# A change to a kernel

A Trainium2 kernel in raw Bass. Each change is traced through the code before it is run; then its result is given, and at the end why.

## The inputs

From the reference program:

~~~python
D_MODEL = 1024
BATCH = 1
SEQ = 512
DEPTH = 1
GRID_W = 64
CTX_LEN = 256
D_MIX = D_MODEL
GLA_WIDTH = D_MIX // 2
POOL_WIDTH = D_MIX - GLA_WIDTH
GLA_HEADS = 4
GLA_DV = GLA_WIDTH // GLA_HEADS
GLA_DK = GLA_DV // 2
GLA_QK = GLA_HEADS * GLA_DK
GATE_RANK = 16
GATE_NORMALIZER = 16.0
GLA_CHUNK = 64
POOL_GROUPS = 4
POOL_GC = POOL_WIDTH // POOL_GROUPS
POOL_WINDOWS = (2, 4, 8, 16)
N_EXPERTS = 32
TOP_K = 4
D_FF = D_MODEL
SWIGLU_LIMIT = 7.0
SWIGLU_ALPHA = 1.702
EXPERT_BLOCK = 128
N_MOD = 6
EPS = 1e-6
D_IN = 2 * GLA_QK + 2 * GLA_WIDTH + 2 * GATE_RANK + POOL_WIDTH
SPLIT_POINTS = (GLA_QK, 2 * GLA_QK, 2 * GLA_QK + GLA_WIDTH, 2 * GLA_QK + 2 * GLA_WIDTH,
                2 * GLA_QK + 2 * GLA_WIDTH + GATE_RANK, 2 * GLA_QK + 2 * GLA_WIDTH + 2 * GATE_RANK)
CHUNK = 64
D_MIX_2 = D_MODEL
N_GROUPS = 4
GW = D_MIX_2 // N_GROUPS
HEAD_DIM = 64
N_HEADS_GROUP = GW // HEAD_DIM
ATTN_LEFT_CHUNKS = 8
N_BAND = ATTN_LEFT_CHUNKS + 1
REL_CLIP = 256
NEG_INF = -1e30
def setup_inputs(seed=0):
    out = dict(first_inputs(seed))
    for name, value in second_inputs(seed + 1).items():
        if name != "x":
            out[name + "_2"] = value
    return out
def setup_inputs(seed=0):
    import zlib
    import numpy as np
    out = dict(_drawn_inputs(seed))
    spreads = {}
    factors = {'norm_mix_w': 3.553,
     'gla_norm_w': 6.421,
     'b_router': 20.713,
     'b_gu': 33.716,
     'b_down': 39.03,
     'attn_rel_bias_2': 2.909,
     'rwkv_w2_2': 4.448,
     'rwkv_a0_2': 2.799,
     'rwkv_ln_b_2': 5.35,
     'lru_ba_2': 64.0,
     'lru_bx_2': 41.637,
     'norm_mlp_w': 8.0}
    for name, (base, spread) in spreads.items():
        noise = np.random.default_rng([zlib.crc32(name.encode()), seed]).standard_normal(out[name].shape)
        drawn = base * np.exp(spread * noise) if base else spread * noise
        out[name] = __import__('jax').numpy.asarray(drawn.astype(out[name].dtype))
    for name, factor in factors.items():
        out[name] = (out[name] * factor).astype(out[name].dtype)
    return out
~~~

## The kernel

This version passes the check below. Parts that the changes do not touch are left out, as marked.

~~~python
from contextlib import ExitStack
import numpy as np
import concourse.bass as bass
from concourse import mybir
F32 = mybir.dt.float32
I32 = mybir.dt.int32
U32 = mybir.dt.uint32
BF16 = mybir.dt.bfloat16
F16 = mybir.dt.float16
ALU = mybir.AluOpType
ACT = mybir.ActivationFunctionType
AX_X = mybir.AxisListType.X
P = 128
D = 1024
KD = D // P
T = 512
TT = T // P
# ... lines 18 to 20 left out
CH = 64
# ... lines 22 to 36 left out
SLOTS = 6
# ... lines 38 to 42 left out
class Weights:
    def __init__(self, nc, top, k, a):
        self.buf = k.W
        self.jobs = []
        self.first = {}
# ... lines 48 to 64 left out
        self.slot = [home(n) for n in range(len(self.jobs))]
        self.loaded = [top.enter_context(nc.semaphore(f"weights_loaded_{s}")) for s in range(SLOTS)]
        self.used = top.enter_context(nc.semaphore("weights_used"))
    def tile(self, n):
        kk, w = self.jobs[n][1]
        s = self.slot[n]
        return self.buf[:, s * SLOT:s * SLOT + kk * w].rearrange("p (k n) -> p k n", k=kk)
# ... lines 72 to 86 left out
class Kit:
# ... lines 88 to 91 left out
    def semaphore(self, name):
        self.count += 1
        self.taken.append(self.nc.alloc_semaphore(name=f"{name}_{self.count}"))
# ... lines 95 to 103 left out
    def link(ins):
        count[0] += 1
        ins.then_inc(sem, 1)
        eng.wait_ge(sem, count[0])
    return link
def scratch(k, slot, offset, *dims):
    lo = slot * SLOT + offset
    v = k.W[:, lo:lo + int(np.prod(dims))]
    if len(dims) == 1:
        return v
    names = "abcd"[:len(dims)]
    return v.rearrange(f"p ({' '.join(names)}) -> p {' '.join(names)}", **dict(zip(names, dims)))
PROJ_POOL, PROJ_K, PROJ_Q, PROJ_V, PROJ_G, PROJ_END = 0, 4, 8, 10, 16, 20
STATE_TILES = (4, 5, 0, 3, 1, 2)
ADA_COLUMNS = (0, 2, 1, 3, 6, 7, 8, 9, 4, 5, 10, 11)
ADA_HOME = (0, 1, 2, 3) + (0,) * 8
ADA_TURN = (1, 1, 1, 1) + tuple(range(2, 10))
NO_ROW = 4 * T * 4
POOL_STEPS = sum(5 + 2 * (q + 1) for q in range(4))
def phase_first(nc, k, a, moe, ex):
    ps = k.ps
    with ExitStack() as st:
        sem = lambda n: k.semaphore(n)
        sb = lambda n, s, d=F32: st.enter_context(nc.sbuf_tensor(n, s, d))
        slot = [scratch(k, s, 0, KD, 512) for s in range(3)] + [scratch(k, 3, 2048, KD, 512)]
# ... lines 129 to 156 left out
        junk, rows, rows2, brows = late[:, 0:D], late[0:2 * KD, D:D + P], late[:, D + P:D + 2 * P], late[0:48, D + 2 * P:D + 3 * P]
        bcol, bg = sb("b_ada_cols", [P, 48]), k.high[:, 3584:4096]
        sig, narrow = sb("sigmoid_c", [P, 2 * KD]), moe.parts[:, 512:768].rearrange("p (k n) -> p k n", k=KD)
# ... lines 160 to 166 left out
        hot = late[:, 1024:1536].rearrange("p (i q e) -> p i q e", i=TT, q=TOPK)
# ... lines 168 to 172 left out
        br, base, shw, before = sb("b_router_sb", [P, E_]), sb("logit_base", [P, E_]), sb("shift_w", [P, E_]), sb("M_before", [P, 2, E_])
        selc = sb("sel_cols", [96, E_])
        r_ms, r_rt = sb("r_ms", [P, TT]), sb("r_rt", [P, TT])
        vals, idx, idxf = sb("vals", [P, TT, 8]), sb("idx", [P, TT, 8], U32), sb("idxf", [P, TT, 8])
        gaps, destf = moe.weights, sb("destf", [P, TT * TOPK])
        nb, nbi = sb("nb", [P, E_]), sb("nb_int", [P, E_], I32)
# ... lines 179 to 185 stand in the diff
        x_in = [sem(f"x_in_{i}") for i in range(NT)]
        res_in = sem("residual_in")
# ... lines 188 to 194 left out
        tr, kdone, u, sdone, sc, masked, summed = (sem(n) for n in ("kd_tr", "kd_done", "u", "s_done", "scores", "masked", "a_sum"))
# ... lines 196 to 205 left out
        gate = lambda t: ADA_COLUMNS[t] // 2 in (2, 5)
# ... lines 207 to 220 left out
        jobs = [(lambda kk, m=m: w_pool_in[:, kk, tile(m)], lambda kk: hT[:, kk, 0:T], T) for m in range(4)]
# ... lines 222 to 457 left out
        def _(pe):
# ... lines 459 to 468 left out
            def spread(t):
# ... lines 470 to 754 left out
        def _(dve):
# ... lines 756 to 1051 left out
            spread = lambda t, n: t.rearrange("p (j o) -> p j o", o=1).to_broadcast([P, t.shape[1], n])
            link(dve.tensor_tensor(lo_rows, iota[:, 0:SUB].rearrange("p (o l) -> p o l", o=1).to_broadcast([P, TT * TOPK, SUB]), spread(dlof[:], SUB), ALU.is_equal))
            dve.tensor_tensor(lo_rows, lo_rows, spread(y_of[:], SUB), ALU.mult).then_inc(lod, 1)
            for js in (slice(0, 8), slice(8, 16)):
# ... lines 1056 to 1063 stand in the diff
def constants():
    s, t = np.arange(P)[:, None], np.arange(P)[None, :]
    same = (s // CH) == (t // CH)
    upper = s < t
    ones64 = same.astype(np.float32) / CH
# ... lines 1069 to 1071 left out
    for q in range(4):
        wd = 2 << q
        lo, hi = wd // 2, wd - 1 - wd // 2
        cnt = lambda n: np.minimum(np.arange(n) + hi + 1, n) - np.maximum(np.arange(n) - lo, 0)
        inv[0, q] = (1.0 / (cnt(8)[:, None] * cnt(64)[None, :]).astype(np.float32)).reshape(T)
    return {
# ... lines 1078 to 1081 left out
        "const_ones64": ones64,
        "const_hg_masks": np.stack([(s // (2 * l) == u // (2 * l)) & (s % (2 * l) < l) & (u % (2 * l) >= l) for l in (1, 2, 4, 8, 16, 32)], 1).astype(np.int32),
        "const_solve_masks": np.stack([(s // (2 * l) == u // (2 * l)) & (s % (2 * l) < l) & (u % (2 * l) >= l) for l in (1, 2, 4, 8, 16, 32)], 1).astype(np.float32),
# ... lines 1085 to 1090 stand in the diff
        "const_sel": (np.arange(96)[:, None] % E_ == np.arange(E_)[None, :]).astype(np.float32),
    }
def program(nc, a, out):
    k = Kit(nc)
    with ExitStack() as top:
        gsb = lambda n, s, d=F32: top.enter_context(nc.sbuf_tensor(n, s, d))
        k.W = gsb("W", [P, SLOTS * SLOT])
        k.ps = [top.enter_context(nc.psum_tensor(f"ps{i}", [P, 512], F32)) for i in range(8)]
        k.ident = gsb("ident", [P, P])
# ... lines 1100 to 1105 left out
        k.y = nc.dram_tensor("moe_y", (NO_ROW + P, D // 4), F32).ap()
        with ExitStack() as moe:
            sb = lambda n, s, d=F32: moe.enter_context(nc.sbuf_tensor(n, s, d))
            k.high = sb("W_high", [P, HIGH_CHUNKS * CHUNK])
            m = Names()
# ... lines 1111 to 1117 stand in the diff
            m.sel = m.parts[0:96, 3 * D // 2:].bitcast(BF16)
            m.no_row = sb("no_row", [P, 2])
            m.x_rows, m.y_rows = sb("x_rows", [P, 256]), sb("y_rows", [P, 256])
            m.idx4, m.y_idx = sb("slot_rows", [P, MAX_SUBS + 2], I32), sb("slot_results", [P, MAX_SUBS + 2], I32)
            ex = Experts(nc, k, a)
# ... lines 1123 to 1129 left out
E_ = 32
TOPK = 4
SUB = 32
MAX_SUBS = 128
GU_CHUNKS = 8
CHUNKS = GU_CHUNKS + 4
CHUNK = 2048
FIRST_LAG = 2
HOMES = [("W", c) for c in (0, 1, 8, 10)] + [("H", 0), ("H", 1), ("T", 0), ("T", 1)] + [("W", c) for c in (11, 6, 7, 2, 3, 4, 5)] + [("H", 3), ("H", 4), ("H", 5), ("W", 9), ("H", 2), ("R", 0), ("R", 1)]
MOE_SLOTS = len(HOMES)
BY_PE = 2
ADDS = TOPK - BY_PE + 2
EARLY_COLS = (128, 256)
HIGH_CHUNKS = 6
class Experts:
    def __init__(self, nc, k, a):
        self.mem = {"W": k.W, "H": k.high, "T": k.turned, "R": k.h[:].rearrange("p a b -> p (a b)")}
# ... lines 1147 to 1149 left out
    def view(self, n):
        mem, c = HOMES[n % MOE_SLOTS]
# ... lines 1152 to 1160 left out
def phase_moe(nc, k, a, w, m, ex, hT_all):
    ps = k.ps
    with ExitStack() as st:
        sem = lambda n: k.semaphore(n)
        sb = lambda n, s, d=F32: st.enter_context(nc.sbuf_tensor(n, s, d))
# ... lines 1166 to 1168 left out
        gate, sig, up, hid = (sb(n, [P, 256]) for n in ("gate", "sig", "up", "hidden"))
        hT = sb("hidden_turned", [P, KD, SUB])
        yb, g4 = m.y_rows, sb("gate_quarters", [P, 256])
        xs_2, hT_2, yb_2 = sb("x_modulated_2", [P, KD, SUB]), sb("hidden_turned_2", [P, KD, SUB]), k.gate_rows[:, 1, 0:256]
        idx_set, x_in, x_turn, x_scaled, x_ready = (sem(n) for n in ("idx_set", "x_rows_in", "x_turn", "x_scaled", "x_ready"))
        gu_done, gated, upd, sigd, prod, hid_ready, h_ready = (sem(n) for n in ("gu_done", "gated", "up_done", "sig_done", "prod", "hid_ready", "h_ready"))
        gathers, scatters = sem("gathers"), sem("scatters")
# ... lines 1176 to 1182 stand in the diff
        ex.read = [sem(f"chunk_read_{c}") for c in range(CHUNKS)]
        combine = Combine(nc, k, st, w, m, hT_all, hid, (gate, up, sig))
        block = st.enter_context(nc.Block())
        gu_bank, down_bank, gu_bank_2, down_bank_2 = ps[0], ps[1], ps[2], ps[3]
        LAST = E_ - 1
        def quarter(v, j):
            return v.rearrange("p s (c j m) -> p s c j m", c=4, j=4)[:, :, :, j, :]
        gu_out = lambda j, bank=gu_bank: bank[SUB * j:SUB * (j + 1), :].rearrange("p (s c m) -> p s c m", s=2, c=4)
        def total(eng):
# ... lines 1192 to 1201 stand in the diff
                for n in range(e * CHUNKS + MOE_SLOTS, min((e + 1) * CHUNKS + MOE_SLOTS, E_ * CHUNKS)):
                    sp.wait_ge(ex.read[(n - MOE_SLOTS) % CHUNKS], subs)
                    ex.load(sp, n)
                if e == E_ - 1:
# ... lines 1206 to 1216 stand in the diff
            def gather(out, column, landed):
                pool.indirect_dma_start(out, None, m.xn, bass.IndirectOffsetOnAxis(ap=column, axis=0), bounds_check=4 * T - 1, oob_is_err=False).then_inc(landed, 16)
            def next_gather(u, ahead):
                before = u + (ahead - 1)
                pool.wait_ge(x_in, before * 16)
                pool.wait_ge(x_turn, u + ahead)
                pool.tensor_copy(rows_idx[:], m.idx4[:, bass.ds(u + ahead, 1)]).then_inc(idx_set, 1)
                pool.wait_ge(idx_set, before)
                pool.sem_inc(gathers, 1)
                gather(xg[:], rows_idx[:, 0:1], x_in)
            def scatter(u, held=yb[:]):
                pool.wait_ge(y_out, u * 16 + 16)
                pool.tensor_copy(to_idx[:, 0:1], m.y_idx[:, bass.ds(u, 1)]).then_inc(to_set, 1)
                pool.wait_ge(to_set, u + 1)
                pool.wait_ge(y_ready, u + 2)
                pool.sem_inc(scatters, 1)
                pool.indirect_dma_start(m.y, bass.IndirectOffsetOnAxis(ap=to_idx[:, 0:1], axis=0), held, None, bounds_check=NO_ROW - 1, oob_is_err=False).then_inc(y_out, 16)
            def scatter_pair(u):
                pool.wait_ge(y_out, u * 16 + 16)
                pool.tensor_copy(to_idx[:], m.y_idx[:, bass.ds(u, 2)]).then_inc(to_set, 2)
                for part, held in enumerate((yb[:], yb_2)):
                    pool.wait_ge(to_set, u + 1)
                    pool.wait_ge(y_ready, u + (part + 2))
                    pool.sem_inc(scatters, 1)
# ... lines 1241 to 1247 stand in the diff
            end = total(pool)
            with pool.Fori(0, start, 2) as i:
                u = pool.snap(i)
                next_gather(u, 2)
                next_gather(u, 3)
                scatter_pair(u)
            next_gather(start, 2)
            with pool.Fori(start, last_but_one) as i:
                u = pool.snap(i)
                next_gather(u, 3)
                scatter(u)
            next_gather(first, 1)
            scatter(last_but_one)
            scatter(pool.value_load(m.table[0:1, E_ + 1:E_ + 2], min_val=2 * LAST - 1, max_val=MAX_SUBS - 3))
# ... lines 1262 to 1269 stand in the diff
        @block.tensor
        def _(pe):
            def gate_up(e, u, fresh):
# ... lines 1273 to 1275 left out
                for kk in range(KD):
                    n = e * CHUNKS + kk
                    if fresh:
                        ex.wait(pe, n)
                    for j in range(4):
                        last = pe.matmul(gu_out(j), xs[:, kk, :], quarter(ex.view(n), j), start=kk == 0, stop=False)
                    last.then_inc(ex.read[kk], 1)
# ... lines 1283 to 1321 left out
            def down_pair(e, u, lag):
                pe.wait_ge(y_ready, u + 1)
                sel = m.sel[:, e * SUB:(e + 1) * SUB]
                for step in range(GU_CHUNKS // 2 + lag):
                    for rows, bank, ready, c in ((hT, down_bank, 1, step), (hT_2, down_bank_2, 2, step - lag)):
                        if 0 <= c < GU_CHUNKS // 2:
# ... lines 1328 to 1330 left out
                            if ready == 1:
                                ex.wait(pe, n)
                            for kk in (2 * c, 2 * c + 1):
                                for j in range(4):
                                    last = pe.matmul(bank[SUB * j:SUB * (j + 1), 0:256], rows[:, kk, :],
                                                     ex.view(n)[:, kk % 2, j * 256:(j + 1) * 256], start=kk == 0, stop=False)
                            last.then_inc(ex.read[GU_CHUNKS + c], 1)
                            if kk == KD - 1:
# ... lines 1339 to 1344 stand in the diff
                if e in (0, LAST):
                    if e:
                        down(e - 1, lo - 1, False)
                    with pe.Fori(lo if e else 0, hi, 2) as i:
                        u = pe.snap(i)
# ... lines 1350 to 1356 stand in the diff
                    down(e - 1, lo - 1, False)
                with pe.Fori(lo + 1, hi) as i:
# ... lines 1359 to 1362 left out
        def _(act):
            def sigmoid(u):
# ... lines 1365 to 1376 stand in the diff
            wide = lambda i: k.modc[:, i, :, 0].rearrange("p (q o) -> p q o", o=1).to_broadcast([P, KD, SUB])
            def place_x(u, rows=xs, landed=None, held=xg):
# ... lines 1379 to 1386 left out
                dve.tensor_tensor(rows[:], xmul[:], wide(2), ALU.add).then_inc(x_ready, 1)
            dve.sem_inc(gated, 1)
            dve.sem_inc(upd, 1)
            for j in range(4):
                r = slice(SUB * j, SUB * (j + 1))
                dve.tensor_copy(g4[r, :], k.gate_rows[r, 1, 256 * j:256 * (j + 1)]).then_inc(g4_ready, 1)
            dve.wait_ge(g4_ready, 4)
            dve.tensor_reduce(share[:], m.weights[:], AX_X, ALU.add).then_inc(shares, 1)
            dve.wait_ge(shares, 1)
# ... lines 1396 to 1401 stand in the diff
                dve.tensor_scalar(up[:], gu_bank[:, 256:512], SWIGLU_LIMIT, -SWIGLU_LIMIT, ALU.min, ALU.max).then_inc(upd, 1)
                place_x(u + 1)
                dve.wait_ge(upd, u + 2)
                dve.wait_ge(gated, u + 2)
                dve.scalar_tensor_tensor(out=up[:], in0=up[:], scalar=1.0, in1=gate[:], op0=ALU.add, op1=ALU.mult).then_inc(prod, 1)
                dve.wait_ge(prod, u + 1)
                dve.wait_ge(sigd, u + 1)
                dve.tensor_tensor(hid[:].rearrange("p (c k x) -> p c x k", c=4, k=2), by_row(up), by_row(sig), ALU.mult).then_inc(hid_ready, 1)
# ... lines 1410 to 1412 left out
                dve.wait_ge(y_ready, u + 1)
                dve.transpose(hT[:].rearrange("p k t -> p (k t)"), hid[:]).then_inc(h_ready, 1)
            def result(u):
                dve.wait_ge(y_out, u * 16 + 16)
                dve.wait_ge(down_done, u + 1)
                dve.tensor_tensor(yb[:], down_bank[:, 0:256], g4[:], ALU.mult).then_inc(y_ready, 1)
# ... lines 1419 to 1431 left out
            def results(u):
                dve.wait_ge(y_out, u * 16 + 16)
                dve.wait_ge(down_done, u + 1)
                dve.tensor_tensor(yb[:], down_bank[:, 0:256], g4[:], ALU.mult).then_inc(y_ready, 1)
                dve.wait_ge(down_done, u + 2)
                dve.tensor_tensor(yb_2, down_bank_2[:, 0:256], g4[:], ALU.mult).then_inc(y_ready, 1)
            place_x(0, landed=x_first, held=yb)
            start = dve.value_load(m.table[0:1, 1:2], min_val=2, max_val=MAX_SUBS - 2)
            with dve.Fori(0, start, 2) as i:
# ... lines 1441 to 1445 left out
                results(u)
            sub_block(start, False)
            first = dve.value_load(m.table[0:1, LAST:LAST + 1], min_val=2 * LAST, max_val=MAX_SUBS - 2)
            with dve.Fori(start + 1, first) as i:
# ... lines 1450 to 1497 stand in the diff
    def keep(self, i):
        return self.k.h[:, i, :], self.gained[:, i, :], self.root[:, i, 0:1]
    def vector(self, dve):
        k, m, hT = self.k, self.m, self.hT
        ps, root, VR = k.ps, self.root, VEC["norm_mix_pre_2"]
        def add(i, q):
            dve.wait_ge(self.got[i][q], 16)
            if q > BY_PE:
# ... lines 1506 to 1512 stand in the diff
                half = k.h[:, i, 512 * s:512 * s + 512]
                dve.wait_ge(self.summed, 2 * i + s + 1)
                dve.tensor_tensor(half, ps[2 * i + s][:], half, ALU.add).then_inc(self.added, 1)
        def scales(i):
# ... lines 1517 to 1521 left out
            dve.tensor_scalar(self.diag[:, i % 2, :], k.ident[:], root[:, i, 1:2], None, ALU.mult).then_inc(self.diags, 1)
        def gain(i):
            dve.wait_ge(self.added, ADDS * (i + 1))
# ... lines 1525 to 1539 left out
    def gpsimd(self, pool):
        ms, root, eps_v = self.ms, self.root, self.eps_v
        link = linker(pool, self.vch)
        for i in range(TT):
# ... lines 1544 to 1546 left out
            pool.tensor_scalar(root[:, i, 1:2], ms[:, i, 1:2], 1.0 / D, eps_v[:, i:i + 1], ALU.mult, ALU.add).then_inc(self.means, 1)
            if i < TT - 1:
                continue
            pool.wait_ge(self.rec, i + 1)
            pool.wait_ge(self.sq, 2 * i + 2)
# ... lines 1552 to 1567 stand in the diff
                for kk in range(4):
                    last = pe.matmul(ps[2 * i + s][:, tile(kk)], self.gained[:, i, tile(4 * s + kk)], self.diag[:, i % 2, :], start=True, stop=True)
                last.then_inc(self.tr, 1)
        sums(0)
        sums(1)
        sums(2)
        def project(j, col):
            if j == 0:
                pe.wait_ge(self.ev_a, 4)
                self.w.wait(pe, first)
            for kk in range(KD):
                pe.matmul(ps[j][:, 0:T // 2], self.w.tile(first)[:, kk, col:col + P], self.hT[:, kk, 0:T // 2], start=kk == 0, stop=kk == KD - 1)
        first = self.w.first["in2"]
        turn(0)
        sums(3)
        turn(1)
        turn(2)
# ... lines 1585 to 1591 stand in the diff
            act.wait_ge(self.added, ADDS * (i + 1))
            act.activation(self.junk, k.h[:, i, :], ACT.Square, accum_out=ms[:, i, 0:1]).then_inc(self.sq, 1)
            act.wait_ge(self.sq, 2 * i + 1)
            act.wait_ge(self.gains, i + 1)
            act.activation(self.junk, self.gained[:, i, :], ACT.Square, accum_out=ms[:, i, 1:2]).then_inc(self.sq, 1)
            act.wait_ge(self.sq, 2 * i + 2)
        def roots(i):
            act.wait_ge(self.means, i + 1)
            act.activation(root[:, i, :], root[:, i, :], ACT.Sqrt).then_inc(self.sd, 1)
        def turned(i, s):
            act.wait_ge(self.tr, 2 * i + s + 1)
            for kk in range(4 * s, 4 * s + 4):
                last = act.activation(hT[:, kk, tile(i)], ps[2 * i + s][:, tile(kk % 4)], ACT.Copy, scale=k.vec[:, VR + kk:VR + kk + 1])
            last.then_inc(self.ev_a, 1)
        def keep(i):
            out, gained, scale = self.keep(i)
            act.wait_ge(self.rec, i + 1)
            act.activation(out, gained, ACT.Copy, scale=scale).then_inc(self.kept, 1)
        def route(i):
            for q in range(BY_PE):
# ... lines 1612 to 1617 stand in the diff
        roots(0)
        for i in range(1, TT - 1):
            squares(i)
            turned(i - 1, 0)
            roots(i)
            turned(i - 1, 1)
            keep(i - 1)
        squares(TT - 1)
        roots(TT - 1)
        turned(TT - 2, 0)
        keep(TT - 2)
        turned(TT - 1, 0)
        act.wait_ge(self.kept, TT - 1)
        act.wait_ge(self.ev_a, 2 * TT - 2)
# ... lines 1632 to 1639 left out
class Mix:
    def __init__(self, nc, k, stack, room, mixT, hT):
        sb = lambda n, s, d=F32: stack.enter_context(nc.sbuf_tensor(n, s, d))
        at = KD * T
# ... lines 1644 to 1646 left out
        self.lo = room[:, at + 20 * T:at + 21 * T]
# ... lines 1648 to 1653 left out
        W = lambda slot, i: scratch(k, slot, 1024 * i, 2, T)
        M = [mixT[:, 2 * i:2 * i + 2, :] for i in range(4)]
        G = [k.gate_rows[:, i, :].rearrange("p (m t) -> p m t", m=2) for i in range(2)]
        X = [W(2, i) for i in range(4)]
# ... lines 1658 to 1675 left out
        self.LT, self.TT, self.Lak, self.T = (pairs(W(5, i)) for i in range(4))
# ... lines 1677 to 1688 left out
def phase_mix_first(nc, k, a, w, hT, x):
    ps = k.ps
    L = w.first["in2"]
    jobs = []
    def feat(tile, col, dst):
        jobs.append((L + tile, lambda kk: w.tile(L + tile)[:, kk, col:col + P], lambda kk: hT[:, kk, :], T, dst))
    def tok(tile, col, dst):
        for i in range(TT):
            jobs.append((L + tile, lambda kk, i=i: hT[:, kk, i * P:(i + 1) * P], lambda kk: w.tile(L + tile)[:, kk, col:col + 256], 256, dst[:, i, :]))
# ... lines 1698 to 1711 left out
    with ExitStack() as st:
        sem = lambda n: k.semaphore(n)
        sb = lambda n, s, d=F32: st.enter_context(nc.sbuf_tensor(n, s, d))
# ... lines 1715 to 1938 left out
        def _(dve):
# ... lines 1940 to 2068 left out
            def place(j):
                for par in range(2):
                    dve.wait_ge(lev, 2 * j + par + 1)
                    src = ps[4 + 2 * (j % 2) + par][:].rearrange("p (q t) -> p q t", t=CH)
                    if j == 0:
                        dve.tensor_tensor(par_heads(x.A, par), src, x.eye[:, :].rearrange("p (o t) -> p o t", o=1).to_broadcast([P, 8, CH]), ALU.mult).then_inc(cp, 1)
                    else:
                        dve.copy_predicated(par_heads(x.A, par), masks[:, j - 1:j, :].to_broadcast([P, 8, CH]), src).then_inc(cp, 1)
# ... lines 2077 to 2104 left out
def phase_mix_second(nc, k, a, w, x, hT, room, hid):
    ps = k.ps
    LV = 6
    O2 = w.first["out2"]
    with ExitStack() as st:
        sem = lambda n: k.semaphore(n)
        sb = lambda n, s, d=F32: st.enter_context(nc.sbuf_tensor(n, s, d))
# ... lines 2112 to 2126 left out
        up = Up(nc, k, w, st, hT, hid, out2)
# ... lines 2128 to 2167 left out
        def _(pe):
# ... lines 2169 to 2277 left out
            for c in range(2):
                for i in range(TT):
                    n = 2 * i + c
                    for h in range(4):
                        rows, col = halfs[h % 2], (h // 2) * 256 + i * CH
# ... lines 2283 to 2588 left out
class PostNorm:
    def __init__(self, nc, k, st, tag, wrow, room):
        sem = lambda n: k.semaphore(n + tag)
        sb = lambda n, s, d=F32: st.enter_context(nc.sbuf_tensor(n + tag, s, d))
# ... lines 2593 to 2595 left out
        self.w_in, self.sq, self.vch, self.summed, self.sd, self.done = (sem(n) for n in ("post_w_in", "post_sq", "post_vch", "post_sum", "post_sd", "post_done"))
    def sync(self, sp):
        sp.dma_start(self.w.rearrange("p a b -> p (a b)"), self.wrow.rearrange("(o d) -> o d", o=1).to_broadcast([P, D])).then_inc(self.w_in, 16)
    def scalar(self, act, i, mm):
        for s in range(2):
            act.wait_ge(mm, 2 * i + s + 1)
            act.activation(self.junk, self.k.ps[2 * i + s][:], ACT.Square, accum_out=self.ms[:, i, s:s + 1]).then_inc(self.sq, 1)
            act.wait_ge(self.sq, 2 * i + s + 1)
        act.wait_ge(self.summed, i + 1)
        act.activation(self.rt[:, i:i + 1], self.rt[:, i:i + 1], ACT.Sqrt, scale=1.0 / D).then_inc(self.sd, 1)
# ... lines 2606 to 2621 left out
class Out2:
    EARLY = (2, 3, 6, 7, 0, 1)
    LATE = (4, 5)
    def __init__(self, nc, k, a, w, st, mixT, hT, room):
        sem = lambda n: k.semaphore(n)
        sb = lambda n, s, d=F32: st.enter_context(nc.sbuf_tensor(n, s, d))
# ... lines 2628 to 2645 left out
    def end(self, pe, i, half):
# ... lines 2647 to 2649 left out
    def tensor(self, pe, up):
        self.end(pe, 0, 0)
        self.end(pe, 0, 1)
        self.end(pe, 1, 0)
        self.end(pe, 1, 1)
        for i in (2, 3):
            for half in range(2):
                self.begin(pe, i, half)
                self.end(pe, i, half)
                if i == 2:
                    self.turn(pe, half)
                else:
                    pe.wait_ge(self.mm, 2 * i + half + 1)
                    pe.sem_inc(self.w.used, 1)
        self.turn(pe, 2)
        up.begin(pe)
        self.turn(pe, 3)
    def scalar(self, act):
        for i in range(TT):
            self.post.scalar(act, i, self.mm)
            for s in range(2):
                act.wait_ge(self.post.done, 2 * i + s + 1)
                act.activation(self.junk[:, 0:512], self.k.h[:, i, s * 512:(s + 1) * 512], ACT.Square, accum_out=self.ms[:, i, s:s + 1]).then_inc(self.hsq, 1)
                act.wait_ge(self.hsq, 2 * i + s + 1)
            act.wait_ge(self.hsum, i + 1)
            act.activation(self.rt[:, i:i + 1], self.rt[:, i:i + 1], ACT.Sqrt, scale=1.0 / D).then_inc(self.hroot, 1)
# ... lines 2676 to 2701 left out
class Up:
    UNITS = 16
    ORDER = (1, 2, 5, 6, 7, 3, 4)
# ... lines 2705 to 2707 left out
    def __init__(self, nc, k, w, st, hT, hid, out2):
        sem = lambda n: k.semaphore(n)
        sb = lambda n, s, d=F32: st.enter_context(nc.sbuf_tensor(n, s, d))
# ... lines 2711 to 2714 left out
        self.lo, self.hi = lo, hi = slice(0, 256), slice(256, 512)
# ... lines 2716 to 2745 left out
    def tensor(self, pe):
        for n in range(self.UNITS):
            j = n // 2
            if n >= 2:
                if n % 2 == 0:
                    self.w.wait(pe, self.L + j)
                pe.wait_ge(self.mixed, self.at_sum(n - 2, "c21"))
                self.multiply(pe, n, 1)
                self.multiply(pe, n, 2)
            for p in (5, 6, 7, 3, 4):
                if n == 0 and p >= 4:
                    pe.wait_ge(self.tform, {5: 1, 6: 2, 7: 3, 4: 4}[p])
                if n % 2 == 0 and p != 4:
                    pe.wait_ge(self.sform, 4 * j + {5: 1, 6: 2, 7: 3, 3: 4}[p])
                self.multiply(pe, n, p)
            if n % 2 == 1:
                pe.wait_ge(self.product, 7 * n + 7)
                pe.sem_inc(self.w.used, 1)
    def scalar(self, act):
        for n in range(self.UNITS):
            act.wait_ge(self.product, self.written(n, 1))
            if n >= 2:
                act.wait_ge(self.sqd, self.at_block(n - 2, "c21"))
            act.activation(self.U[:, n % 2, 0, :], self.bank(n, 1), ACT.Copy).then_inc(self.kept, 1)
# ... lines 2770 to 2784 left out
    def vector(self, dve):
        lo, hi = self.lo, self.hi
# ... lines 2787 to 2821 left out
def phase_mlp_down(nc, k, a, w, hid, hT, out):
    ps = k.ps
    L = w.first["mlp2"]
    STEPS = 2 * DOWN_CHUNKS
    FIRST = (1, 2, 5, 6, 7, 3, 4)
    LAST = (1, 2, 6, 5, 3, 7, 4)
    FORMED = {5: 2, 6: 4, 7: 6, 3: 7, 4: 8}
    BANK = ({1: 0, 2: 1, 3: 2, 4: 3, 5: 4, 6: 5, 7: 6}, {1: 7, 2: 0, 5: 1, 6: 5, 7: 2, 3: 4, 4: 6})
    with ExitStack() as st:
        sem = lambda n: k.semaphore(n)
        sb = lambda n, s, d=F32: st.enter_context(nc.sbuf_tensor(n, s, d))
# ... lines 2833 to 2840 left out
        sq, summed, root, recd, scaled, added = (sem(n) for n in ("post_sq", "post_sum", "post_root", "post_rec", "post_scaled", "post_added"))
# ... lines 2842 to 2846 left out
        def left(s):
            i, c = divmod(s, DOWN_CHUNKS)
            lo, hi = slice(2 * c, 2 * c + 2), slice(16 + 2 * c, 18 + 2 * c)
# ... lines 2850 to 2993 left out
def build(nc, inputs):
# ... lines 2995 to 3005 left out
    out = nc.dram_tensor("out_0", (1, T, D), F32, kind="ExternalOutput").ap()
    program(nc, a, out)
    return arrays
# ... lines 3009 to 3014 stand in the diff
~~~

## The check

Each version is built for the chip and then run in the instruction-level simulator with its race detector on. The run must end, and the outputs must be finite and agree with the reference within bounds. A version can fail by a data race, a semaphore race, a deadlock, NaN or inf, wrong values, a read of memory that it has not written, or a refusal by the build. The simulator fills memory that was never written with NaN and refuses most reads of bytes that still belong to an earlier tile. The race detector takes semaphore waits and drains, with what follows from them, as order. Queue order serves between TensorE's matmuls and transposes, except in the row-tile case below; on another engine it does not order a compute instruction's write after an earlier compute instruction's read, whatever the distance. It also counts as data races, when nothing orders them, two engines on one PSUM bank and 32-partition quadrant, reads included; two matmuls from different row tiles of one tiling mode into one bank and quadrant; and two Pool instructions in which different Q7 cores both read or both write the same 16 partitions, the cores being counted from each operand's start partition. A wait on an engine's compute instruction covers its earlier compute instructions. Most reads of SBUF or PSUM bytes last written under another tensor's name are refused, padding included.

## Change 1, to the kernel above

~~~diff
--- before.py
+++ after.py
@@ -179,7 +179,7 @@
         dest_i = sb("dest", [P, TT * TOPK], I32)
         dlo, dhi = (sb(n, [P, TT * TOPK], I32) for n in ("dest_lo", "dest_hi"))
         dlof, dhif = (sb(n, [P, TT * TOPK]) for n in ("dest_lo_f", "dest_hi_f"))
-        tabf, one_row = sb("tabf", [P, E_ + 3]), sb("one_row", [P, E_])
+        tabf, one_row = sb("tabf", [P, E_ + 4]), sb("one_row", [P, E_])
         c_in, vec_in, vec_in_2, gk_in, const_in, r_in, v_in, inv_in, bg_in = (sem(n) for n in (
             "c_in", "vec_in", "vec_in_2", "w_gk_in", "const_in", "w_r_in", "w_v_in", "pool_inv_in", "b_gate_in"))
         slot_in, pool_in = [sem(f"slot_in_{s}") for s in range(4)], [sem(f"w_pool_in_{p}") for p in range(4)]
@@ -1056,8 +1056,10 @@
                 dve.tensor_tensor(hi_hot[:, js, :], iota[:].rearrange("p (o n) -> p o n", o=1).to_broadcast([P, 8, MAX_SUBS]), spread(dhif[:, js], MAX_SUBS), ALU.is_equal).then_inc(hid, 1)
             dve.tensor_tensor(gaps[:], vals[:, :, 0:TOPK], vals[:, :, 0:1].to_broadcast([P, TT, TOPK]), ALU.subtract).then_inc(gapd, 1)
             dve.tensor_scalar(tabf[:, E_ + 1:E_ + 2], tabf[:, E_ - 1:E_], -1.0, None, ALU.add)
-            link(dve.tensor_scalar(tabf[:, E_ + 2:E_ + 3], tabf[:, E_ - 1:E_], -2.0, None, ALU.add))
+            dve.tensor_scalar(tabf[:, E_ + 2:E_ + 3], tabf[:, E_ - 1:E_], -2.0, None, ALU.add)
+            link(dve.tensor_scalar(tabf[:, E_ + 3:E_ + 4], tabf[:, E_:E_ + 1], -2.0, None, ALU.add))
             dve.tensor_copy(moe.table[:], tabf[0:1, :]).then_inc(tab, 1)
+            dve.tensor_copy(moe.hot_last[:], hot[:, :, :, E_ - 1])
             dve.wait_ge(slot_mm, 1)
             link(dve.tensor_scalar(moe.y_idx[:, 0:MAX_SUBS], ps[2][:, 0:MAX_SUBS], moe.no_row[:, 0:1], None, ALU.add))
             dve.tensor_scalar(moe.idx4[:, 0:MAX_SUBS], moe.y_idx[:, 0:MAX_SUBS], NO_ROW + 4 * T - 1, None, ALU.bitwise_and).then_inc(idx_ready, 1)
@@ -1085,6 +1087,7 @@
         "const_eye64": (s == u).astype(np.float32),
         "const_tri64": np.stack([s < u, s <= u], 1).astype(np.float32),
         "const_upper": upper.astype(np.float32),
+        "const_token_row": np.arange(T, dtype=np.float32)[None, :],
         "const_iota": np.arange(MAX_SUBS, dtype=np.float32)[None, :],
         "const_result_rows": (4.0 * (np.arange(P)[:, None, None] + P * np.arange(TT)[None, :, None]) + 4 * T * np.arange(TOPK) - NO_ROW).astype(np.float32).reshape(P, TT * TOPK),
         "const_no_row": np.stack([NO_ROW + np.arange(P) // SUB, 4 * (np.arange(P) % SUB)], 1).astype(np.float32),
@@ -1111,7 +1114,8 @@
             m.xn = nc.dram_tensor("moe_xn", (T * 4, 256), F32).ap()
             m.y = k.y
             m.h = nc.dram_tensor("moe_h", (T, D), F32).ap()
-            m.table = sb("sub_table", [1, E_ + 3], I32)
+            m.table = sb("sub_table", [1, E_ + 4], I32)
+            m.hot_last = sb("chose_last", [P, TT, TOPK])
             m.weights = sb("route_w", [P, TT, TOPK])
             m.parts = sb("bias_and_sel", [P, 3 * D // 2 + E_ * SUB // 2])
             m.bias = m.parts[0:96, 0:3 * D // 2].bitcast(BF16)
@@ -1176,7 +1180,9 @@
         down_done, y_ready, y_out, g4_ready = (sem(n) for n in ("down_done", "y_ready", "y_rows_out", "gate_quarters"))
         to_idx = sb("to_idx", [P, 2], I32)
         to_set = sem("to_idx_set")
-        w_one = sb("first_signal", [1, 1])
+        own, own_idx, own_tok = sb("last_slots", [P, 2, T]), sb("last_results", [P, 2], I32), sb("last_tokens", [P, 4])
+        own_i, own_w = sb("last_tokens_i", [P, 2], I32), sb("last_weights", [P, TT])
+        own_set, own_row, own_diag, own_mm, own_done, y_zero = (sem(n) for n in ("last_set", "token_row_in", "last_diagonals", "last_spread", "last_ready", "zero_rows_out"))
         x_first = sem("first_x_rows_in")
         share, shares = sb("exp_sums", [P, TT]), sem("route_shares")
         gain_in = sem("final_gain_in")
@@ -1192,10 +1198,11 @@
             return eng.value_load(m.table[0:1, E_:E_ + 1], min_val=2 * E_, max_val=MAX_SUBS - 2)
         @block.sync
         def _(sp):
-            first_in = w.first["in2"]
             sp.wait_ge(x_first, 16)
             for n in range(18, MOE_SLOTS):
                 ex.load(sp, n)
+            all_but_last = sp.value_load(m.table[0:1, E_ + 3:E_ + 4], min_val=2 * LAST, max_val=MAX_SUBS - 4)
+            sp.dma_start(own[:, 1, :], a["const_token_row"].to_broadcast([P, T])).then_inc(own_row, 16)
             sp.dma_start(k.gate_rows[:, 0, :], a["final_norm_w"].rearrange("(o d) -> o d", o=1).to_broadcast([P, D])).then_inc(gain_in, 16)
             for e in range(E_):
                 subs = sp.value_load(m.table[0:1, e + 1:e + 2], min_val=2 * e + 2, max_val=MAX_SUBS - 2)
@@ -1206,11 +1213,10 @@
                     for p in (MOE_SLOTS - 2, MOE_SLOTS - 1):
                         last = max(q for q in range(E_ * CHUNKS) if q % MOE_SLOTS == p)
                         sp.wait_ge(ex.read[last % CHUNKS], subs)
-                    combine.load_h(sp)
-                    sp.dma_start(w.tile(first_in), w.jobs[first_in][0]).then_inc(w.loaded[w.slot[first_in]], 16)
             sp.wait_ge(gain_in, 16)
-            end = total(sp)
-            sp.wait_ge(y_out, end * 16 + 16)
+            sp.wait_ge(y_zero, 16)
+            sp.wait_ge(y_out, all_but_last * 16 + 16)
+            sp.wait_ge(ex.read[4], subs)
             combine.sync(sp)
         @block.gpsimd
         def _(pool):
@@ -1241,7 +1247,9 @@
                     pool.indirect_dma_start(m.y, bass.IndirectOffsetOnAxis(ap=to_idx[:, part:part + 1], axis=0), held, None, bounds_check=NO_ROW - 1, oob_is_err=False).then_inc(y_out, 16)
             gather(yb[:], m.idx4[:, 0:1], x_first)
             gather(xg[:], m.idx4[:, 1:2], x_in)
-            pool.dma_start(w_one[:], a["const_no_row"][0:1, 0:1]).then_inc(y_out, 16)
+            pool.wait_ge(own_set, 3)
+            pool.indirect_dma_start(m.y, bass.IndirectOffsetOnAxis(ap=own_idx[:, 0:1], axis=0), sig[:], None, bounds_check=NO_ROW - 1, oob_is_err=False).then_inc(y_out, 16)
+            pool.indirect_dma_start(m.y, bass.IndirectOffsetOnAxis(ap=own_idx[:, 1:2], axis=0), sig[:], None, bounds_check=NO_ROW - 1, oob_is_err=False).then_inc(y_zero, 16)
             start = pool.value_load(m.table[0:1, 1:2], min_val=2, max_val=T // SUB)
             first = pool.value_load(m.table[0:1, LAST:LAST + 1], min_val=2 * LAST, max_val=MAX_SUBS - 2)
             last_but_one = pool.value_load(m.table[0:1, E_ + 2:E_ + 3], min_val=2 * LAST - 2, max_val=MAX_SUBS - 4)
@@ -1262,8 +1270,8 @@
             with pool.Fori(first, end, 2) as i:
                 u = pool.snap(i)
                 next_gather(u, 2)
+                next_gather(u, 3)
                 scatter_pair(u)
-                next_gather(u, 3)
             pool.wait_ge(x_in, end * 16 + 16)
             pool.sem_inc(gathers, 1)
             combine.gpsimd(pool)
@@ -1339,6 +1347,10 @@
                                 for j in range(4):
                                     last = pe.matmul(bank[SUB * j:SUB * (j + 1), 0:256], sel, m.bias[:, 2 * D + j * 256:2 * D + (j + 1) * 256], start=False, stop=True)
                                 last.then_inc(down_done, 1)
+            pe.wait_ge(own_diag, 5)
+            for i in range(TT):
+                spread = pe.matmul(ps[4][:, i * P:(i + 1) * P], gate[:, 0:P], own[:, 0, i * P:(i + 1) * P], start=True, stop=True)
+            spread.then_inc(own_mm, 1)
             for e in range(E_):
                 lo = pe.value_load(m.table[0:1, e:e + 1], min_val=2 * e, max_val=MAX_SUBS - 2)
                 hi = pe.value_load(m.table[0:1, e + 1:e + 2], min_val=2 * e + 2, max_val=MAX_SUBS - 2)
@@ -1350,7 +1362,8 @@
                         gate_up_pair(e, u, 0 if e else FIRST_LAG)
                         down_pair(e, u, 2 if e else 4)
                     if e:
-                        combine.tensor(pe)
+                        pe.wait_ge(own_done, 2)
+                        combine.tensor(pe, own, y_ready, hi)
                     continue
                 gate_up(e, lo, True)
                 if e > 1:
@@ -1365,12 +1378,15 @@
                 act.wait_ge(gated, u + 2)
                 act.activation(sig[:], gate[:], ACT.Sigmoid, scale=1.702).then_inc(sigd, 1)
             act.sem_inc(y_ready, 1)
+            act.wait_ge(y_out, 16)
+            act.wait_ge(y_zero, 16)
             end = total(act)
             with act.Fori(0, end) as i:
                 sigmoid(act.snap(i))
             act.wait_ge(hid_ready, end)
             act.wait_ge(shares, 3)
-            combine.scalar(act)
+            act.wait_ge(own_done, 4)
+            combine.scalar(act, (yb, yb_2), y_ready, end)
         @block.vector
         def _(dve):
             by_row = lambda t: t[:].rearrange("p (c x k) -> p c x k", c=4, k=2)
@@ -1396,6 +1412,26 @@
             dve.reciprocal(share[:], share[:]).then_inc(shares, 1)
             dve.wait_ge(shares, 2)
             dve.tensor_tensor(m.weights[:], m.weights[:], share[:].rearrange("p (i o) -> p i o", o=1).to_broadcast([P, TT, TOPK]), ALU.mult).then_inc(shares, 1)
+            dve.wait_ge(shares, 3)
+            dve.memset(sig[:], 0.0).then_inc(own_set, 1)
+            last_pair = dve.value_load(m.table[0:1, E_ + 3:E_ + 4], min_val=2 * LAST, max_val=MAX_SUBS - 4)
+            dve.tensor_copy(own_idx[:], m.y_idx[:, bass.ds(last_pair, 2)]).then_inc(own_set, 1)
+            dve.wait_ge(own_set, 2)
+            dve.tensor_scalar(m.y_idx[:, bass.ds(last_pair, 2)], own_idx[:], NO_ROW, None, ALU.bitwise_or).then_inc(own_set, 1)
+            own_wq = up[:, 0:TT * TOPK].rearrange("p (i q) -> p i q", q=TOPK)
+            dve.tensor_tensor(own_wq, m.hot_last[:], m.weights[:], ALU.mult).then_inc(shares, 1)
+            dve.wait_ge(shares, 4)
+            dve.tensor_reduce(own_w[:], own_wq, AX_X, ALU.add).then_inc(shares, 1)
+            dve.memset(gate[:, 0:P], 1.0).then_inc(own_diag, 1)
+            dve.wait_ge(shares, 5)
+            for i in range(TT):
+                dve.tensor_scalar(own[:, 0, i * P:(i + 1) * P], k.ident[:], own_w[:, i:i + 1], None, ALU.mult).then_inc(own_diag, 1)
+            dve.tensor_scalar(own_i[:], own_idx[:], 4 * T - 1, 2, ALU.bitwise_and, ALU.arith_shift_right).then_inc(shares, 1)
+            dve.tensor_scalar(own_tok[:, 2:4], own_idx[:], NO_ROW, 4096.0, ALU.is_ge, ALU.mult).then_inc(shares, 1)
+            dve.wait_ge(shares, 7)
+            dve.tensor_copy(own_tok[:, 0:2], own_i[:]).then_inc(shares, 1)
+            dve.wait_ge(shares, 8)
+            dve.tensor_tensor(own_tok[:, 0:2], own_tok[:, 0:2], own_tok[:, 2:4], ALU.add).then_inc(shares, 1)
             def sub_block(u, after):
                 dve.wait_ge(gu_done, u + 1)
                 dve.tensor_scalar(gate[:], gu_bank[:, 0:256], SWIGLU_LIMIT, None, ALU.min).then_inc(gated, 1)
@@ -1450,48 +1486,58 @@
                 sub_block(dve.snap(i), True)
             place_x(first + 1, xs_2)
             result(dve.value_load(m.table[0:1, E_ + 1:E_ + 2], min_val=2 * LAST - 1, max_val=MAX_SUBS - 3))
+            dve.wait_ge(shares, 9)
+            dve.wait_ge(own_mm, 1)
+            dve.wait_ge(own_row, 16)
+            for c in range(2):
+                dve.scalar_tensor_tensor(out=own[:, c, :], in0=own[:, 1, :], scalar=own_tok[:, c:c + 1], in1=ps[4][:], op0=ALU.is_equal, op1=ALU.mult).then_inc(own_done, 1)
+            for rows in combine.own_rows:
+                dve.memset(rows, 0.0).then_inc(own_done, 1)
             end = total(dve)
             with dve.Fori(first, end, 2) as i:
                 u = dve.snap(i)
                 hidden(u, u, gu_bank, hT)
                 hidden(u, u + 1, gu_bank_2, hT_2)
-                results(u)
                 place_x(u + 2)
                 place_x(u + 3, xs_2)
+                results(u)
             dve.wait_ge(gain_in, 16)
             dve.wait_ge(shares, 3)
             combine.vector(dve)
 class Combine:
-    ORDER = (3, 2, 4, 5)
+    PLANES = (("W", 7), ("W", 9), ("H", 3), ("H", 4), ("H", 5), ("W", 4), ("W", 5), ("W", 8))
+    ORDER = ((4, 0), (5, 0), (2, 1), (1, 4), (3, 4))
     def __init__(self, nc, k, st, w, m, hT, spare, routes):
         sem = lambda n: k.semaphore(n)
         sb = lambda n, s, d=F32: st.enter_context(nc.sbuf_tensor(n, s, d))
         self.k, self.w, self.m, self.hT = k, w, m, hT
-        self.rows = [scratch(k, w.slot[w.first["in2"] + c], 0, TOPK, D) for c in self.ORDER]
+        place = lambda mem, c: {"W": k.W, "H": k.high}[mem][:, c * CHUNK:(c + 1) * CHUNK].rearrange("p (q n) -> p q n", q=2)
+        self.rows = [[place(*self.PLANES[2 * i + q // 2])[:, q % 2, :] for q in range(TOPK)] for i in range(TT)]
         self.gained = k.high[:, 0:TT * D].rearrange("p (i n) -> p i n", i=TT)
         self.fw, self.junk = k.gate_rows[:, 0, :], k.high[:, TT * D:(TT + 1) * D]
         self.ms, self.root, self.eps_v = sb("c_ms", [P, TT, 2]), sb("c_root", [P, TT, 2]), sb("c_eps_v", [P, TT])
         self.diag = spare[:].rearrange("p (b n) -> p b n", b=2)
         self.route = [b[:].rearrange("p (q n) -> p q n", q=BY_PE) for b in routes]
-        self.routes, self.summed = sem("route_diagonals"), sem("planes_summed")
+        self.routes, self.summed, self.down_read, self.own_y = sem("route_diagonals"), sem("planes_summed"), sem("last_pieces_read"), sem("last_rows_wide")
+        self.own_rows = [k.high[:, 5 * D:6 * D], sb("last_rows", [P, D])[:]]
         self.h_in = [sem(f"h_back_{i}") for i in range(TT)]
         self.got = [[sem(f"got_{i}_{q}") for q in range(TOPK)] for i in range(TT)]
         self.added, self.gains, self.vch, self.sq, self.means, self.sd, self.rec, self.diags, self.tr, self.ev_a, self.ev_v, self.kept, self.kept_p = (sem(n) for n in (
             "added", "gained", "vch", "c_sq", "c_means", "c_sd", "c_rec", "c_diags", "c_tr", "c_ev_a", "c_ev_v", "x_kept", "x_kept_p"))
-    def load_h(self, sp):
-        for i in range(TT):
-            sp.dma_start(self.k.h[:, i, :], self.m.h[i * P:(i + 1) * P, :]).then_inc(self.h_in[i], 16)
     def sync(self, sp):
         w, m = self.w, self.m
         for i in range(TT):
+            sp.dma_start(self.k.h[:, i, :], m.h[i * P:(i + 1) * P, :]).then_inc(self.h_in[i], 16)
             for q in range(TOPK):
                 lo = q * 4 * T + i * 4 * P
-                sp.dma_start(self.rows[i][:, q, :], m.y[lo:lo + 4 * P, :].rearrange("(t q) c -> t (q c)", q=4)).then_inc(self.got[i][q], 16)
-        n = w.first["in2"] + 1
+                sp.dma_start(self.rows[i][q], m.y[lo:lo + 4 * P, :].rearrange("(t q) c -> t (q c)", q=4)).then_inc(self.got[i][q], 16)
+        n = w.first["in2"]
         sp.dma_start(w.tile(n), w.jobs[n][0]).then_inc(w.loaded[w.slot[n]], 16)
-        for i, c in enumerate(self.ORDER):
+        sp.wait_ge(self.down_read, 1)
+        for c, tiles in self.ORDER:
             n = w.first["in2"] + c
-            sp.wait_ge(self.added, ADDS * (i + 1))
+            if tiles:
+                sp.wait_ge(self.added, ADDS * tiles)
             sp.dma_start(w.tile(n), w.jobs[n][0]).then_inc(w.loaded[w.slot[n]], 16)
     def gain(self, i):
         return self.gained[:, i, :], self.k.h[:, i, :], self.fw
@@ -1506,7 +1552,7 @@
                 dve.wait_ge(self.added, i * ADDS + q - BY_PE)
             else:
                 dve.wait_ge(self.h_in[i], 16)
-            dve.scalar_tensor_tensor(out=k.h[:, i, :], in0=self.rows[i][:, q, :], scalar=m.weights[:, i, q:q + 1], in1=k.h[:, i, :], op0=ALU.mult, op1=ALU.add).then_inc(self.added, 1)
+            dve.scalar_tensor_tensor(out=k.h[:, i, :], in0=self.rows[i][q], scalar=m.weights[:, i, q:q + 1], in1=k.h[:, i, :], op0=ALU.mult, op1=ALU.add).then_inc(self.added, 1)
         def add_sums(i):
             dve.wait_ge(self.added, i * ADDS + TOPK - BY_PE)
             for s in range(2):
@@ -1552,16 +1598,22 @@
             out, gained, scale = self.keep(i)
             pool.tensor_scalar(out, gained, scale, None, ALU.mult).then_inc(self.kept_p, 1)
         pool.wait_ge(self.kept_p, 1)
-    def tensor(self, pe):
+    def tensor(self, pe, own, y_ready, end):
         ps, tile = self.k.ps, lambda i: slice(i * P, (i + 1) * P)
+        pe.wait_ge(y_ready, end + 1)
+        pe.sem_inc(self.down_read, 1)
         def sums(i):
             pe.wait_ge(self.routes, BY_PE * (i + 1))
             for q in range(BY_PE):
                 pe.wait_ge(self.got[i][q], 16)
                 for s in range(2):
-                    last = pe.matmul(ps[2 * i + s][:], self.route[i % 3][:, q, :], self.rows[i][:, q, 512 * s:512 * s + 512], start=q == 0, stop=q == BY_PE - 1)
-                    if q == BY_PE - 1:
-                        last.then_inc(self.summed, 1)
+                    pe.matmul(ps[2 * i + s][:], self.route[i % 3][:, q, :], self.rows[i][q][:, 512 * s:512 * s + 512], start=q == 0, stop=False)
+            if i == 0:
+                pe.wait_ge(self.own_y, 8)
+            for s in range(2):
+                for c in range(2):
+                    last = pe.matmul(ps[2 * i + s][:], own[:, c, tile(i)], self.own_rows[c][:, 512 * s:512 * s + 512], start=False, stop=c == 1)
+                last.then_inc(self.summed, 1)
         def turn(i):
             pe.wait_ge(self.diags, i + 1)
             for s in range(2):
@@ -1585,7 +1637,7 @@
         project(0, EARLY_COLS[0])
         turn(3)
         project(1, EARLY_COLS[1])
-    def scalar(self, act):
+    def scalar(self, act, y, y_ready, end):
         k, ms, root, hT = self.k, self.ms, self.root, self.hT
         ps, VR, tile = k.ps, VEC["norm_mix_pre_2"], lambda i: slice(i * P, (i + 1) * P)
         def squares(i):
@@ -1612,6 +1664,11 @@
                 act.activation(self.route[i % 3][:, q, :], k.ident[:], ACT.Copy, scale=self.m.weights[:, i, q:q + 1]).then_inc(self.routes, 1)
         for i in range(3):
             route(i)
+        act.wait_ge(y_ready, end + 1)
+        for c in range(2):
+            for j in range(4):
+                r = slice(SUB * j, SUB * (j + 1))
+                act.activation(self.own_rows[c][r, 256 * j:256 * (j + 1)], y[c][r, :], ACT.Copy).then_inc(self.own_y, 1)
         squares(0)
         act.wait_ge(self.summed, 2)
         route(3)
@@ -3009,6 +3066,6 @@
 def kernel(**inputs):
     import concourse.bacc as bacc
     from concourse.bass_utils import run_bass_kernel_spmd
-    nc = bacc.Bacc("TRN2", target_bir_lowering=False, num_devices=1)
+    nc = bacc.Bacc("TRN2", target_bir_lowering=False, num_devices=1, dynamic_dma_scratch_size=8192)
     arrays = build(nc, inputs)
     return run_bass_kernel_spmd(nc, [arrays], core_ids=[0]).results[0]["out_0"]
~~~

### Trace

1. The diff, in order.
 - `tabf` and `m.table` grow to E_+4. Column E_+3 = total − 2. `moe.hot_last` is copied from `hot`. A constant `const_token_row` is added.
 - phase_moe: new tiles `own` [P,2,T], `own_idx`, `own_tok`, `own_i`, `own_w`; six new semaphores; `w_one` goes.
 - sync: loads `own[:,1,:]`, drops `load_h`, and ends on `y_zero` 16, `y_out` all_but_last*16+16 and `ex.read[4]`.
 - gpsimd: two zero scatters from `sig` replace the `w_one` DMA. In the last loop `next_gather(u, 3)` precedes `scatter_pair(u)`.
 - tensor: four matmuls into ps[4] from `gate[:, 0:P]` and `own[:,0,:]`; waits on `own_done` 2 before combine.
 - scalar: waits on the zero scatters; later copies yb, yb_2 into `own_rows`.
 - vector: builds the last pair's indices, diagonals and tokens, then two `scalar_tensor_tensor` into `own`, then memsets. `results(u)` moves after the `place_x` calls.
 - Combine: new `PLANES`, `ORDER`, `own_rows`, `down_read`, `own_y`; two more matmuls per bank.
 - DMA scratch size 8192.

2. Table. `tabf[:, E_ + 3:E_ + 4]` is written under `link`, which waits on that instruction and so covers the two before it, ahead of `moe.table`. Total is 64 to 126, so E_+3 is 62 to 124; the bounds are 2*31 = 62 and 128−4 = 124. Closed.

3. Does the first zero scatter stand in for the `w_one` signal? `y_out` gets 16 from it, and scatter u waits u*16+16: u = 0 gives 16. The second zero scatter has its own semaphore `y_zero`. `sig` is zeroed and the indices are masked before `own_set` 3, for which Pool waits. ScalarE writes `sig` only after `y_out` 16 and `y_zero` 16. Closed.

4. Rewriting `m.y_idx`. `own_idx` is copied (own_set 2, waited), then `bitwise_or` with NO_ROW = 8192 is written to the same two columns. Later Pool reads come after own_set 3. The pair's scatters therefore fall out of bounds and are dropped, with `oob_is_err=False`. Sound.

5. The diagonals. `own_wq` lies in `up`; `shares` 4 orders the reduce after its write and `shares` 5 the diagonals after `own_w`. PE waits `own_diag` 5 = memset plus four. DVE's next write of `gate`, in `hidden`, waits gu_done u+1, and those PE matmuls follow the spread. Closed.

6. The token columns. `own_i` and `own_tok[:, 2:4]` reach `shares` 6 and 7, the copy 8 (after wait 7), and the add 9 (after wait 8). The in-place add reads and writes the same elements in one instruction. `dve.wait_ge(shares, 9)` precedes the use. The DMA of the token row is covered by `own_row` 16, and `own_mm` 1 covers PE's reads of `own[:, 0, :]` and its writes of ps[4].

7. The two products, by hand, with `own[:, 1, :]` holding token numbers:
 - c = 0: `out=own[:, 0, :]`, `in0=own[:, 1, :]`, `in1=ps[4][:]`, then_inc own_done to 1.
 - c = 1: `out=own[:, 1, :]`, `in0=own[:, 1, :]`, then_inc own_done to 2.
 Is the write of `own[:, 1, :]` by c = 1 ordered after the read of it by c = 0? The loop body is one instruction; no `wait_ge(own_done, 1)`, drain or other wait stands between them. The waits on shares, own_mm and own_row all precede the loop, so they cover nothing of c = 0. The check states that on an engine other than TensorE queue order does not order a write after an earlier read. The bytes are the same 512 fp32 columns on all 128 partitions. The pair is unordered.

8. Could something else order it? The Trainium skill's VectorE page describes a DRAIN after each DVE op but calls it a start-to-start gap, not a visibility fence; the detector counts waits and explicit drains only. Elsewhere the printed code waits between such accesses: `shares` 1, 2 between the reduce of `m.weights` and its rewrite, `sq` between uses of `self.junk`. The suspicion stands.

9. The numbers themselves: c = 0 produces weight where token equals own_tok column 0, and c = 1's in-place form reads each element before writing it, so values in issue order would be right. The trouble is the ordering alone.

10. Remaining places. Homes: there are 22, and expert 31's chunks 372 to 383 sit at positions 20, 21 and 0 to 9. `own_rows[0]` = high[5D:6D] lies in H2, position 19, whose last chunk is 371, expert 30's last down chunk. DVE's memset follows `result` of row first−1, which waits for that down. Closed. `PLANES` takes W8, position 2, chunk 376, kk = 4 of expert 31: `sp.wait_ge(ex.read[4], subs)` covers it. The other planes sit at positions 10 and 13 to 18, last used by expert 30 or earlier.

11. Last loop order. Gather u+3 waits `x_turn` u+3, given by `place_x(u + 2)`, now before `results(u)`. `results` waits `y_out` u*16+16, which needs only earlier scatters. No cycle shows. `y_out` at all_but_last*16+16 is the value Pool also awaits before the last pair, so later increments cannot fill it.

12. Combine. ACT's copies wait y_ready end+1 and own_done 4; PE waits own_y 8 = 2*4; PE waits own_done 2 before using `own`, and ps[4] is rewritten after that. The space total cannot be formed from printed lines; 8 KiB of scratch is released against 4 KiB for `own`, 4 KiB for `last_rows` and small tiles.

13. Weighing: the only fault found is the unordered overwrite of `own[:, 1, :]` by the second product after the first one's read, present on every schedule since no wait lies between. The forecast is a data race report on that tile.

Verdict before the run: it fails with a data race (chance of passing: 9 in 100).

### Result

The version passed the check.

## Why change 1 passed

A near version failed with a data race:

~~~text
PsumBankConflict: PSUM bank conflict (core 0): PE WRITE(ps0) and the earlier PE WRITE(ps0) both use PSUM bank 0, partitions 0-31, and nothing orders them: the earlier instruction is PE instruction #6955 and engine PE is only synchronized with PE instructions through #6949. PSUM collision: two Tensor Engine matmuls from different row tiles (stationary operands at SBUF partitions 0 and 32, tiling mode 32x128) write the same PSUM bank quadrant (partitions 0-127 and 0-127) without ordering. The PE array runs different row tiles of one tiling mode concurrently; on trn2 this is NRT error 1004 (PSUM_COLLISION) at 4 or more fp32 columns per matmul and silently wrong sums at 1-2 columns.
[cut]
~~~

From that version to this one (the hunks that bear on the fault; 5 others are left out):

~~~diff
--- before.py
+++ after.py
@@ -1386,5 +1386,6 @@
             act.wait_ge(hid_ready, end)
             act.wait_ge(shares, 3)
-            combine.scalar(act)
+            act.wait_ge(own_done, 4)
+            combine.scalar(act, (yb, yb_2), y_ready, end)
         @block.vector
         def _(dve):
@@ -1490,4 +1492,6 @@
             for c in range(2):
                 dve.scalar_tensor_tensor(out=own[:, c, :], in0=own[:, 1, :], scalar=own_tok[:, c:c + 1], in1=ps[4][:], op0=ALU.is_equal, op1=ALU.mult).then_inc(own_done, 1)
+            for rows in combine.own_rows:
+                dve.memset(rows, 0.0).then_inc(own_done, 1)
             end = total(dve)
             with dve.Fori(first, end, 2) as i:
@@ -1515,5 +1519,6 @@
         self.diag = spare[:].rearrange("p (b n) -> p b n", b=2)
         self.route = [b[:].rearrange("p (q n) -> p q n", q=BY_PE) for b in routes]
-        self.routes, self.summed, self.down_read = sem("route_diagonals"), sem("planes_summed"), sem("last_pieces_read")
+        self.routes, self.summed, self.down_read, self.own_y = sem("route_diagonals"), sem("planes_summed"), sem("last_pieces_read"), sem("last_rows_wide")
+        self.own_rows = [k.high[:, 5 * D:6 * D], sb("last_rows", [P, D])[:]]
         self.h_in = [sem(f"h_back_{i}") for i in range(TT)]
         self.got = [[sem(f"got_{i}_{q}") for q in range(TOPK)] for i in range(TT)]
@@ -1604,9 +1609,9 @@
                 for s in range(2):
                     pe.matmul(ps[2 * i + s][:], self.route[i % 3][:, q, :], self.rows[i][q][:, 512 * s:512 * s + 512], start=q == 0, stop=False)
+            if i == 0:
+                pe.wait_ge(self.own_y, 8)
             for s in range(2):
-                for j in (2 * s, 2 * s + 1):
-                    r = slice(SUB * j, SUB * (j + 1))
-                    for c in range(2):
-                        last = pe.matmul(ps[2 * i + s][:, 256 * (j % 2):256 * (j % 2) + 256], own[r, c, tile(i)], y[c][r, :], start=False, stop=c == 1 and j % 2 == 1)
+                for c in range(2):
+                    last = pe.matmul(ps[2 * i + s][:], own[:, c, tile(i)], self.own_rows[c][:, 512 * s:512 * s + 512], start=False, stop=c == 1)
                 last.then_inc(self.summed, 1)
         def turn(i):
@@ -1660,4 +1665,9 @@
         for i in range(3):
             route(i)
+        act.wait_ge(y_ready, end + 1)
+        for c in range(2):
+            for j in range(4):
+                r = slice(SUB * j, SUB * (j + 1))
+                act.activation(self.own_rows[c][r, 256 * j:256 * (j + 1)], y[c][r, :], ACT.Copy).then_inc(self.own_y, 1)
         squares(0)
         act.wait_ge(self.summed, 2)
~~~

The place most easily broken is the pair of added sums in `Combine.tensor`. They add the rows of the last pair of sub-blocks to banks that the `route` matmuls already accumulate into.

The near version took 32 partitions at a time: `own[r, c, tile(i)]` against `y[c][r, :]`, for j = `2 * s` and `2 * s + 1`, both into `ps[2 * i + s]`. For i = 0, s = 0 that is partitions 0 and 32 into ps0, and the message names exactly this: row tiles "0 and 32, tiling mode 32x128", nothing ordering them. Their different columns gave no protection. The PSUM page states the same rule for a bank and quadrant, so the message and page agree.

Here `own[:, c, tile(i)]` and `self.own_rows[c][:, 512 * s:512 * s + 512]` span all 128 partitions, so there is one row tile, and queue order serves between TensorE instructions.

The wide operand needs zeros outside its four blocks. `dve.memset(rows, 0.0)` brings `own_done` to 4, ScalarE waits for 4 and for `y_ready` at `end + 1`, and its eight copies raise `own_y` to 8. PE waits with `pe.wait_ge(self.own_y, 8)` before the first added matmul.

The trace in hindsight. The forecast of step 13 went wrong; it rested on steps 7 and 8: "The pair is unordered." The code indeed has no wait between the two `scalar_tensor_tensor` instructions, and the check's sentence, read literally, covers that write after a read. The run reported nothing, so the two disagree. A likely reason, not printed: the second instruction works in place and itself reads every byte of `own[:, 1, :]` it then writes, which may replace the first read in the detector's record. Step 9 saw the in-place form but used it only for values. The VectorE page warns of stale same-engine reads after writes, which is another case; whether this pair is safe on a chip is not run.

No step asked which row tiles the added matmuls use. Step 12 lists only their waits. The printed `own[:, c, tile(i)]` shows 128 partitions, which closes that risk.

The counts in steps 2, 3, 10 and 11 hold. Step 12's 8 KiB of new tiles equals the scratch released, and the small tiles come on top, so that comparison alone does not close the space.

To carry over. When matmuls are added to an accumulation bank, check the start partition and height of each stationary operand: 32-partition slices from different row tiles of one tiling mode may not share a bank and quadrant unordered, even at different columns, while zero-padded 128-partition operands stay in one row tile.
